# A change to a kernel

A Trainium2 kernel in raw Bass. Each change is traced through the code before it is run; then its result is given, and at the end why.

## The inputs

From the reference program:

~~~python
D_MODEL = 1024
BATCH = 1
SEQ = 256
DEPTH = 1
DEC_BATCH = 1
DEC_SEQ = 1024
PAST_LEN = 256
GRID_W = 64
EPS = 1e-6
D_HY = 512
HY_SHORT = 3
N_BANDS = 8
FILT_EMB = 1 + 2 * N_BANDS
FILT_HID = 64
DECAY_SLOW = -math.log(1e-2) / 1.5
DECAY_FAST = -math.log(1e-2) / 0.3
D_FN = 512
N_FN_GROUPS = 4
FN_GROUP = D_FN // N_FN_GROUPS
D_RG = 1024
N_RG_BLOCKS = 8
RG_BLOCK = D_RG // N_RG_BLOCKS
RG_CONV = 4
RG_C = 8.0
D_FF = -(-8 * D_MODEL // (3 * 256)) * 256
D_IN = 3 * D_HY + D_FN + 2 * D_RG + 3 * D_MODEL
SPLITS = (3 * D_HY, 3 * D_HY + D_FN, 3 * D_HY + D_FN + D_RG, 3 * D_HY + D_FN + 2 * D_RG)
kernel_name = 'hybrid_hyena_fnet_rglru_prefix_step'
_drawn_inputs = setup_inputs
def setup_inputs(seed: int = 0) -> dict:
    key = jax.random.key(seed)
    ks = iter(jax.random.split(key, 48))
    def nrm(shape, scale):
        return jax.random.normal(next(ks), shape, jnp.float32) * scale
    D = D_MODEL
    lam_u = jax.random.uniform(next(ks), (DEPTH, 2, D_RG), jnp.float32, 0.9, 0.999)
    return {
        'x_prompt': nrm((BATCH, SEQ, D), 1.0),
        'x_sample': nrm((DEC_BATCH, DEC_SEQ, D), 1.0),
        'c': nrm((DEC_BATCH, D), 1.0),
        'state_rglru': nrm((DEC_BATCH, DEPTH, 2, D_RG), 0.5),
        'c_ctx': nrm((D,), 1.0),
        'norm1_g': 1.0 + nrm((DEPTH, D), 0.02),
        'norm2_g': 1.0 + nrm((DEPTH, D), 0.02),
        'w_ada': nrm((DEPTH, D, 6 * D), 0.5 * D ** -0.5),
        'b_ada': nrm((DEPTH, 6 * D), 0.01),
        'w_in': nrm((DEPTH, D, D_IN), D ** -0.5),
        'hy_conv_w': nrm((DEPTH, HY_SHORT, 3 * D_HY), HY_SHORT ** -0.5),
        'hy_conv_b': nrm((DEPTH, 3 * D_HY), 0.01),
        'hy_f_w1': nrm((DEPTH, FILT_EMB, FILT_HID), FILT_EMB ** -0.5),
        'hy_f_b1': nrm((DEPTH, FILT_HID), 0.1),
        'hy_f_w2': nrm((DEPTH, FILT_HID, FILT_HID), FILT_HID ** -0.5),
        'hy_f_b2': nrm((DEPTH, FILT_HID), 0.1),
        'hy_f_w3': nrm((DEPTH, FILT_HID, 4 * D_HY), FILT_HID ** -0.5),
        'hy_f_freq': 1.0 + nrm((DEPTH, FILT_HID), 0.1),
        'hy_bias': nrm((DEPTH, 2, D_HY), 0.1),
        'w_a': nrm((DEPTH, D_HY, D), D_HY ** -0.5),
        'w_b': nrm((DEPTH, D_FN, D), D_FN ** -0.5),
        'rg_conv_w': nrm((DEPTH, RG_CONV, D_RG), RG_CONV ** -0.5),
        'rg_conv_b': nrm((DEPTH, D_RG), 0.01),
        'rg_wr': nrm((DEPTH, 2, N_RG_BLOCKS, RG_BLOCK, RG_BLOCK), RG_BLOCK ** -0.5),
        'rg_br': nrm((DEPTH, 2, D_RG), 0.01),
        'rg_wi': nrm((DEPTH, 2, N_RG_BLOCKS, RG_BLOCK, RG_BLOCK), RG_BLOCK ** -0.5),
        'rg_bi': nrm((DEPTH, 2, D_RG), 0.01),
        'rg_lam': jnp.log(lam_u) - jnp.log1p(-lam_u),
        'w_c': nrm((DEPTH, D_RG, D), D_RG ** -0.5),
        'w_o': nrm((DEPTH, D, D), D ** -0.5),
        'w_gu': nrm((DEPTH, D, 2 * D_FF), D ** -0.5),
        'w_down': nrm((DEPTH, D_FF, D), D_FF ** -0.5),
        'final_g': 1.0 + nrm((D,), 0.02),
    }
def setup_inputs(seed=0):
    import zlib
    import numpy as np
    out = dict(_drawn_inputs(seed))
    spreads = {}
    factors = {'state_rglru': 8.0,
     'norm1_g': 3.687,
     'norm2_g': 8.0,
     'rg_br': 29.325,
     'rg_bi': 26.166,
     'final_g': 7.554,
     'rg_conv_b': 6.258}
    for name, (base, spread) in spreads.items():
        noise = np.random.default_rng([zlib.crc32(name.encode()), seed]).standard_normal(out[name].shape)
        drawn = base * np.exp(spread * noise) if base else spread * noise
        out[name] = __import__('jax').numpy.asarray(drawn.astype(out[name].dtype))
    for name, factor in factors.items():
        out[name] = (out[name] * factor).astype(out[name].dtype)
    return out
~~~

## The kernel

This version passes the check below. Parts that the changes do not touch are left out, as marked.

~~~python
import math
from contextlib import ExitStack
import numpy as np
import concourse.bass as bass
from concourse import mybir
F32 = mybir.dt.float32
F32R = mybir.dt.float32r
ALU = mybir.AluOpType
ACT = mybir.ActivationFunctionType
AX_X = mybir.AxisListType.X
P = 128
D = 1024
# ... lines 13 to 16 left out
NT = NL + NC
# ... lines 18 to 29 left out
ADA_FIRST = 8
ROWS_FIRST = ADA_FIRST // 2
# ... lines 32 to 46 left out
R_CONV, R_CONVB, R_BR, R_BI, R_ST = 512, 516, 517, 519, 521
R_ALL = 523
TILES_L1, TILES_L2, TILES_L3 = 16, 16, 24
TILES_A, TILES_C, TILES_O = 4, 8, 8
L2_TILE0 = TILES_L1
L3_TILE0 = L2_TILE0 + TILES_L2
# ... lines 53 to 237 left out
def build_program(nc, dr):
    ctx = ExitStack()
    with ctx:
        def sem(name):
            return ctx.enter_context(nc.semaphore(name))
        def sb(stack, name, shape, dt=F32):
            return stack.enter_context(nc.sbuf_tensor(name, shape, dt))
# ... lines 245 to 247 left out
        st = ExitStack()
# ... lines 249 to 264 left out
        k_bias = sb(ctx, "k_bias", [P, 32])
        sp_w = sb(ctx, "sp_w", [P, 6, 2 * KD])
        sp_pos = sb(ctx, "sp_pos", [P, 2 * KD])
        sp_neg = sb(ctx, "sp_neg", [P, 2 * KD])
        cvec = sb(ctx, "cvec", [P, KD, 2])
        csilu = sb(ctx, "csilu", [P, KD, QUAD])
        banks = ctx.enter_context(nc.psum_tensor("ps", [P, 8 * 512], F32))
        ps = [banks[:, 512 * b:512 * b + 512] for b in range(8)]
        fwd_stack = ExitStack()
        fwd = sb(fwd_stack, "fwd", [P, FH, 3, P])
        filt_ada = sb(fwd_stack, "filt_ada", [P, T])
        h2f = filt_ada[:, 0:HALF_T]
        ada_row = sb(fwd_stack, "ada_row", [P, 512])
        ada_w = [sb(fwd_stack, f"ada_w{s}", [P, KD * 256]) for s in range(2)]
        ident = sb(fwd_stack, "ident", [P, P])
        ada_w += ada_early
        st = ExitStack()
        x_in = sb(st, "x_in", [P, KD, T])
        x_sq_sum = sb(st, "x_sq_sum", [P, T])
        x_sq = [sb(st, f"x_sq{s}", [P, T]) for s in range(2)]
        rstd_ctx = x_sq[1][:, LAT:T]
        f_bias = sb(st, "f_bias", [P, 2])
        u_t = [sb(st, f"u_t{s}", [P, 512]) for s in range(2)]
        rstd_col = sb(st, "rstd_col", [P, 2 * NT])
        rstd_diag = sb(st, "rstd_diag", [P, NT, P])
        f_vec = sb(st, "f_vec", [P, 3])
        f_w1 = sb(st, "f_w1", [FILT_EMB, FILT_HID])
        f_w2 = sb(st, "f_w2", [P, FILT_HID])
        ada_rows = [ada_row] + [sb(st, f"ada_row{r}", [P, 512]) for r in range(1, ROWS_FIRST)]
        st.close()
        st = ExitStack()
        hout = [sb(st, f"hout{s}", [P, T]) for s in range(2)]
        decay = sb(st, "decay", [P, NT, P])
        w3 = sb(st, "w3", [P, 2 * P])
        taps = sb(st, "taps", [P, NT, 2, P])
        tsum = sb(st, "tsum", [P, NT, P])
        kstage = sb(st, "kstage", [P, 2 * FH, P])
        f_a = sb(st, "f_a", [P, 20, P])
        f_t = sb(st, "f_t", [P, 12, P])
        ss_k = sb(st, "ss_k", [P, 2, P])
        taps_sq_b = kstage[:, 0:2 * NT, :]
        st.close()
        st = ExitStack()
        r_b, i_b, a_b = ([sb(st, f"{name}0", [P, T])] for name in ("r_b", "i_b", "a_b"))
# ... lines 309 to 319 stand in the diff
        fn_ch = sb(st, "fn_ch", [P, 4, P])
        fn_t = sb(st, "fn_t", [P, NT, 2, P])
        fn_u = sb(st, "fn_u", [P, NT, P])
        fn_a = sb(st, "fn_a", [P, 20, P])
        fn_c = sb(st, "fn_c", [P, NT, 2, P])
        st.close()
        fn_y = fn_u[:, :, :].rearrange("p n c -> p (n c)")
        fn_tmp = fn_c[:, :, :, :].rearrange("p n d c -> p (n d) c")
        st = ExitStack()
        fwd3 = sb(st, "fwd3", [P, FH, 3, P])
        ident3 = sb(st, "ident3", [P, P])
        inv = sb(st, "inv", [P, FH, 3, P])
        v_b = sb(st, "v_b", [P, T])
        x_b = sb(st, "x_b", [P, T])
        hy_y = sb(st, "hy_y", [P, 20, P])
        g_st = sb(st, "g_st", [P, T])
        z_b = sb(st, "z_b", [P, T])
        sb(st, "under_ztok", [P, 8])
        ztok = sb(st, "ztok", [P, FH, P])
        hy_a = sb(st, "hy_a", [P, 2 * FH, P])
        hy_z = sb(st, "hy_z", [P, 2 * FH, P])
        hy_k = sb(st, "hy_k", [P, 2 * FH, P])
        st.close()
        low_stack = ExitStack()
        z2_hi = sb(low_stack, "z2_hi", [P, 4, T], F32R)
        z2_lo = sb(low_stack, "z2_lo", [P, 4, T], F32R)
        x1 = sb(low_stack, "x1", [P, KD, T])
        st = ExitStack()
        wo_first = [sb(st, "wo_first0", [P, D], F32R)]
        sb(st, "under_side", [P, 136])
        side = [sb(st, f"side{s}", [P, T]) for s in range(2)]
        sb(st, "under_hy_k", [P, 512])
        zraw = [sb(st, f"zraw{s}", [P, T]) for s in range(2)]
        early = ExitStack()
        sb(early, "under_zraw3", [P, 512])
        zraw3 = sb(early, "zraw3", [P, T])
        early.close()
        early = ExitStack()
        wo_first.append(sb(early, "wo_first1", [P, D], F32R))
        early.close()
        sq_end = [sb(st, f"sq_end{s}", [P, 512]) for s in range(2)]
        ident_end = sb(st, "ident_end", [P, P])
        rstd_end = sb(st, "rstd_end", [P, 2 * NT])
# ... lines 363 to 367 left out
        st = ExitStack()
# ... lines 369 to 372 left out
        st = ExitStack()
# ... lines 374 to 391 left out
        rpack_in = [sem(f"rpack_in{s}") for s in range(2)]
        fn_const_in, fn_in, hy_const_in = sem("fn_const_in"), sem("fn_in"), sem("hy_const_in")
# ... lines 394 to 397 left out
        k_stored, zc_stored = sem("k_stored"), sem("zc_stored")
# ... lines 399 to 407 left out
        act_step, dve_step = sem("act_step"), sem("dve_step")
# ... lines 409 to 414 left out
        mod_ready = sem("mod_ready")
        sp_ready = sem("sp_ready")
# ... lines 417 to 429 left out
        xr_ready, xr_used = sem("xr_ready"), sem("xr_used")
        a2_ready = sem("a2_ready")
        m2_ready, root_ready = sem("m2_ready"), sem("root_ready")
        zc_ready, scanned = sem("zc_ready"), sem("scanned")
# ... lines 434 to 453 left out
        ROW_UNIT = tuple(range(5, 5 + ROWS_FIRST))
        TURN_UNIT = 5 + ROWS_FIRST
        u_setup = MixUnits([0] * MIX_BANKS, 6 + ROWS_FIRST)
# ... lines 457 to 491 left out
        def _(sp):
            def load_tile(t, slot):
                sp.dma_start(w_raw[slot][:], stream[t]).then_inc(raw_in[slot], 16)
            def load_ahead(t, slot):
                sp.wait_ge(split_done, t + 1)
                load_tile(t + 2, slot)
            sp.dma_start(feats[:], dr["feats"]).then_inc(filt1_in, 16)
            sp.dma_start(f_w1[:], dr["f_w1"]).then_inc(filt1_in, 16)
            sp.dma_start(f_vec[:], dr["f_vec"]).then_inc(filt_in, 16)
            sp.dma_start(f_w2[:], dr["f_w2"]).then_inc(filt_in, 16)
            sp.dma_start(vec[:], dr["vec"]).then_inc(vec_in, 16)
            sp.dma_start(x_in[:, 0, :], dr["x"][0]).then_inc(x_loaded[0], 16)
            sp.dma_start(cvec[:], dr["cvec"]).then_inc(cvec_in, 16)
            for k in range(1, KD):
                sp.dma_start(x_in[:, k, :], dr["x"][k]).then_inc(x_loaded[k], 16)
            sp.dma_start(ident[:], dr["ident"]).then_inc(ident_in, 16)
            for g in range(ADA_FIRST):
                sp.dma_start(ada_w[g][:], dr["w_ada"][g]).then_inc(ada_in[g], 16)
            load_tile(0, 0)
            load_tile(1, 1)
            sp.dma_start(fwd[:], dr["fwd"]).then_inc(consts_in, 16)
            sp.wait_ge(ada_row_ready, 1)
            for g in range(2):
                sp.dma_start(ada_w[g][:], dr["w_ada"][ADA_FIRST + g]).then_inc(ada_in[g], 16)
            for stored in (k_stored, za_stored, zb_stored, zc_stored, gate_stored, hy_stored[0], hy_stored[1]):
                sp.sem_inc(stored, 16)
            sp.sem_inc(zc_stored, 16)
            sp.wait_ge(h_ready, 3 * KD)
            def load_taps(i):
                sp.dma_start(w3[:], dr["w3"][i]).then_inc(w3_in, 16)
                sp.dma_start(decay[:], dr["decay"][i]).then_inc(decay_in, 16)
            def l1_pass(i, last):
                load_ahead(2 * i + 1, 1)
                if not last:
                    sp.wait_ge(taps_ready, i + 1)
                    load_taps(i + 1)
                sp.wait_ge(hy_conved, 2 * i + 3)
                sp.dma_start(dr["hy_s"][2 * i + 1], hout[1][:]).then_inc(hy_stored[1], 16)
                if not last:
                    load_ahead(2 * i + 2, 0)
                    sp.wait_ge(ada_row_ready, i + (ROWS_FIRST + 1))
                    for g in range(2):
                        sp.dma_start(ada_w[g][:], dr["w_ada"][2 * i + (ADA_FIRST + 2 + g)]).then_inc(ada_in[g], 16)
                    sp.wait_ge(hy_conved, 2 * i + 4)
                    sp.dma_start(dr["hy_s"][2 * i + 2], hout[0][:]).then_inc(hy_stored[0], 16)
# ... lines 537 to 553 stand in the diff
                load_ahead(2 * n + (L2_TILE0 + 1), 1)
                if s:
                    sp.wait_ge(mix_free[u2.bank(FN2_UNIT + 2)], u2.nth(m, FN2_UNIT + 2) + 1)
                    sp.dma_start(dr["zb_s"][m], fn_y).then_inc(zb_stored, 16)
                    sp.wait_ge(zb_stored, 16 * m + 32)
                    if n < KD - 1:
                        sp.dma_start(fn_u[:], dr["hy_s"][m + 13]).then_inc(fn_in, 16)
                    else:
                        sp.dma_start(ident3[:], dr["ident"]).then_inc(hy_const_in, 16)
                        sp.dma_start(fwd3[:], dr["fwd"]).then_inc(hy_const_in, 16)
                        sp.dma_start(inv[:], dr["inv"]).then_inc(hy_const_in, 16)
                        sp.dma_start(v_b[:], dr["hy_s"][0]).then_inc(v_in, 16)
                if n:
                    sp.wait_ge(zc_ready, n + 1)
                if n < KD - 1:
                    sp.dma_start(rpack[1 - s][:], dr["rpack"][n + 1]).then_inc(rpack_in[1 - s], 16)
                if n:
                    sp.wait_ge(zc_stored, 16 * n + 16)
                    sp.dma_start(dr["zc_s"][n - 1], g_ry[1 - s][:]).then_inc(zc_stored, 16)
# ... lines 573 to 578 stand in the diff
                buf, loaded, _, splits = raw_z(n)
                if splits:
                    sp.wait_ge(z_split, splits)
                sp.dma_start(buf[:], src).then_inc(loaded, 16)
            def load_side(n, src):
                if 2 <= n < 10:
                    for b in range(3):
                        sp.wait_ge(*branch_free(n - 2, b))
                elif n >= 10:
                    sp.wait_ge(side_used, n - 9)
                sp.dma_start(side[n % 2][:], src).then_inc(side_in[n % 2], 16)
            z_src = [dr["zb_s"][c] for c in range(4)] + [dr["zc_s"][n] for n in range(8)] + \
                    [dr["za_s"][c] for c in range(4)]
            gate_src = [dr["gate_s"][8 + m] for m in range(8)] + [dr["gate_s"][16 + m] for m in range(8)] + \
                       [dr["gate_s"][m] for m in range(8)]
            def store_gate(c, j):
                for b in range(3):
                    sp.wait_ge(proj_free[b], 6 * c + (L3_TILE0 + j + 2))
                sp.dma_start(dr["gate_s"][6 * c + j], g_st[:]).then_inc(gate_stored, 16)
            def l3_pass(c, first, last):
                t = 6 * c + L3_TILE0
                for order in range(2):
                    load_ahead(t + 3 * order, 3 * order % 2)
                    store_gate(c, 3 * order)
                    if first and order == 0:
                        sp.wait_ge(zc_ready, KD + 1)
                        sp.wait_ge(zc_stored, 16 * KD + 16)
                        sp.dma_start(dr["zc_s"][KD - 1], g_ry[1][:]).then_inc(zc_stored, 16)
                        sp.dma_start(dr["state_out"], fin[:]).then_inc(fin_stored, 16)
                        sp.wait_ge(zc_stored, 16 * (2 + KD))
                    sp.wait_ge(z_ready, 2 * c + (order + 1))
                    sp.dma_start(x_b[:], dr["hy_s"][c + (4 + 4 * order)]).then_inc(xg_in, 16)
                    sp.dma_start(hy_k[:], dr["k_s"][c + 4 * order]).then_inc(k_in, 16)
                    if order == 1 and not last:
                        sp.dma_start(v_b[:], dr["hy_s"][c + 1]).then_inc(v_in, 16)
                    if order == 1 and last:
                        load_z(2, dr["zb_s"][2])
                        load_z(3, dr["zb_s"][3])
                    for g in range(3):
                        j = 3 * order + g
                        if g:
                            load_ahead(t + j, j % 2)
                            store_gate(c, j)
                        if last and order == 1 and g == 1:
# ... lines 623 to 667 left out
        def _(pool):
# ... lines 669 to 672 left out
            for ready in [hy_conved, xr_ready, zc_ready, z_ready] + f_free:
                pool.sem_inc(ready, 1)
            pool.sem_inc(scanned, 2)
# ... lines 676 to 709 left out
        def _(pe):
# ... lines 711 to 734 left out
            def ada_row_unit(units, it, j, slots, loads):
                out, done = mix_unit(units, it, j)
                for n, slot in enumerate(slots):
                    pe.wait_ge(ada_in[slot], loads)
# ... lines 739 to 759 left out
            def row_turn(r):
# ... lines 761 to 767 left out
                if r == ROWS_FIRST - 1:
# ... lines 769 to 807 left out
            def taps_units(units, it, j0, loads):
                pe.wait_ge(w3_in, loads)
# ... lines 810 to 821 left out
            def l1_pass(i, units, it, last):
# ... lines 823 to 835 left out
                ada_turn_unit(units, it, 8, i + (ROWS_FIRST + 1), 0, 512)
# ... lines 837 to 845 left out
            def fnet_channels(c):
                pe.wait_ge(fn_const_in, 32)
                pe.wait_ge(fna_ready, c + 1)
                for j in range(5):
                    out, done = mix_unit(u2, c, FN1_UNIT + j)
                    for s in range(2):
# ... lines 852 to 860 left out
                        for n, (place, m) in enumerate(terms):
                            ins = mm(o, fn_a[:, place, :], fn_ch[:, m:m + 2, :], start=n == 0,
                                     stop=n == len(terms) - 1)
                    ins.then_inc(done, 1)
            def fnet_tokens(c):
                for j in range(5):
                    pe.wait_ge(mix_free[u2.bank(FN1_UNIT + j)], u2.nth(c, FN1_UNIT + j) + 1)
                for j in range(3):
                    out, done = mix_unit(u2, c, FN2_UNIT + j)
                    for f in range(4 * j, min(4 * j + 4, NT)):
                        for part in range(2):
                            ins = mm(out[:, (f % 4) * P:(f % 4 + 1) * P], fn_c[:, f, part, :],
                                     fn_t[:, f, part, :], start=part == 0, stop=part == 1)
                    ins.then_inc(done, 1)
            def l2_pair(m, first):
                for s in range(2):
                    n = 2 * m + s
                    if not (first and s == 0):
                        projection_tile(2 * n + L2_TILE0, 0)
                    if s == 1:
                        fnet_tokens(m)
                    projection_tile(2 * n + (L2_TILE0 + 1), 1)
                    pe.wait_ge(xr_ready, n + 2)
                    pe.wait_ge(rpack_in[s], 16 * m + 16)
                    for j in range(12):
                        out, done = mix_unit(u2, m, RG_UNIT[s] + j)
                        a, e, _ = PIECES[j % 3]
                        mm(out[:, 0:e - a], rpack[s][:, (j // 3) * P:(j // 3 + 1) * P], xr[:, a:e],
# ... lines 889 to 1088 left out
        def _(act):
# ... lines 1090 to 1110 left out
            def take_row(r):
                src, free = take_mix(u_setup, 0, ROW_UNIT[r])
                own(fn(ada_rows[r][:, :], src[:, :], ACT.Copy))
                act.sem_inc(free, 1)
                act.sem_inc(ada_row_ready, 1)
# ... lines 1116 to 1127 left out
            act.sem_inc(free, 1)
            act.sem_inc(rms_ready, 1)
# ... lines 1130 to 1172 left out
                for b, (a, e, seq) in enumerate(PIECES):
                    src, free = take_proj(use, b)
                    at = PAD_CTX if seq else PAD_LAT + a
                    fn(dst[:, at:at + e - a], src[:, 0:e - a], ACT.Copy).then_inc(free, 1)
            def taps_squares(i):
                act.wait_ge(taps_ready, i + 1)
                act.wait_ge(k_stored, 16 * i + 16)
                fn(taps_sq_b, taps[:, :, :, :].rearrange("p n d c -> p (n d) c"), ACT.Square).then_inc(taps_sq, 1)
            def take_k(units, it, unit, j, imag):
                src, free = take_mix(units, it, unit)
                base = FH * imag + 4 * j
                fn(kstage[:, base:base + 4, :].rearrange("p a c -> p (a c)"), src, ACT.Copy).then_inc(free, 1)
            def l1_pass(i, units, it, last):
                conv_base(2 * i + 1, 1)
                src, free = take_mix(units, it, 0)
                act.wait_ge(mod_ready, i + ROWS_FIRST)
                own(fn(ada_row[:, :], src[:, :], ACT.Copy))
                act.sem_inc(free, 1)
                act.sem_inc(ada_row_ready, 1)
                act.wait_ge(ss_ready, i + 1)
                for j in range(3):
                    take_k(units, it, 1 + j, j, 0)
                if not last:
                    conv_base(2 * i + 2, 0)
                else:
                    act.wait_ge(rin_zero, 1)
                    into_padded(L2_TILE0 + 1, rin)
                src, free = take_mix(units, it, 4)
                fn(k_root[:, bass.ds(i, 1), :], src[:, 0:4].unsqueeze(1), ACT.Sqrt, bias=eps[:, 0:1]).then_inc(free, 1)
                for j in range(3):
                    take_k(units, it, 5 + j, j, 1)
                for j in (1, 2, 3, 5, 6, 7):
                    mix_taken(units, it, j)
                act.sem_inc(k_ready, 1)
                if not last:
                    taps_squares(i + 1)
                own.restart()
            conv_base(0, 0)
            taps_squares(0)
            with act.Fori(0, 7) as i:
                l1_pass(i, u1, i, False)
            l1_pass(7, u1_last, 0, True)
            act.wait_ge(sp_ready, 1)
# ... lines 1216 to 1221 stand in the diff
                    src, free = take_mix(u2, c, FN1_UNIT + j)
                    fn(fn_c[:, 2 * j:2 * j + 2, :, :].rearrange("p a b c -> p (a b c)"), src[:, 0:512],
                       ACT.Copy).then_inc(free, 1)
            def take_fnet_tokens(c):
                for j in range(3):
                    src, free = take_mix(u2, c, FN2_UNIT + j)
                    if j < 2:
                        dst = fn_y[:, 0:LAT].rearrange("p (f k) -> p k f", k=NL)[:, 4 * j:4 * j + 4, :]
                        src = src[:, 0:512].rearrange("p (k f) -> p k f", k=4)
                    else:
                        for q in range(2):
                            mix_taken(u2, c, FN2_UNIT + q)
                        dst = fn_y[:, LAT:T].rearrange("p (f k) -> p k f", k=NC)
                        src = src[:, 0:256].rearrange("p (k f) -> p k f", k=2)
                    fn(dst, src, ACT.Copy).then_inc(free, 1)
            def l2_pair(m, first):
                for s in range(2):
                    n = 2 * m + s
                    if not (first and s == 0):
                        act.wait_ge(xr_ready, n + 1)
                        into_padded(2 * n + (L2_TILE0 + 1), rin)
                    if s == 1:
                        take_fnet_tokens(m)
                    act.wait_ge(zc_stored, 16 * n + 16)
                    for b, (a, e, _) in enumerate(PIECES):
                        src, free = take_proj(2 * n + (L2_TILE0 + 2), b)
                        fn(g_ry[s][:, a:e], src[:, 0:e - a], ACT.Gelu_apprx_tanh).then_inc(free, 1)
                    for q in range(2):
                        act.wait_ge(hy_stored[q], 16 * (1 + TILES_L1 // 2))
                    for j in range(12):
                        d, which = j // 6, j // 3 % 2
                        a, e, _ = PIECES[j % 3]
                        if j % 6 == 0:
                            act.wait_ge(scanned, 2 * n + (d + 1))
                        src, free = take_mix(u2, m, RG_UNIT[s] + j)
                        bias = (R_BR, R_BI)[which] + d
                        fn((r_b, i_b)[which][d][:, a:e], src[:, 0:e - a], ACT.Sigmoid,
                           bias=rpack[s][:, bias:bias + 1]).then_inc(free, 1)
                    for d in range(2):
                        for j in range(3):
                            mix_taken(u2, m, RG_UNIT[s] + 6 * d + j)
                        if d == 0:
                            act.wait_ge(zc_ready, n + 1)
# ... lines 1265 to 1282 left out
            def l3_pass(c, first, last):
                for order in range(2):
# ... lines 1285 to 1292 left out
                    if order == 0:
                        act.wait_ge(xr_ready, 1 + KD)
# ... lines 1295 to 1456 left out
        def _(dve):
# ... lines 1458 to 1464 left out
            def mix_taken(units, it, j):
                dve.wait_ge(mix_free[units.bank(j)], units.nth(it, j) + 1)
            def proj_taken(use):
                for b in range(3):
                    dve.wait_ge(proj_free[b], use + 1)
            dve.wait_ge(filt_in, 32)
            ts(f_bias[:, :], f_vec[:, 0:2], f_vec[:, 2:3], None, ALU.mult).then_inc(f_bias_set, 1)
            def sum_square(k):
                dve.wait_ge(sq_ready, k + 1)
                if k >= 2:
                    dve.wait_ge(x_sq_summed, k - 1)
                tt(x_sq_sum[:], x_sq_sum[:], x_sq[k % 2][:], ALU.add).then_inc(x_sq_summed, 1)
            def reduce_angle(layer):
                for j in range(2):
                    mix_taken(u_setup, 0, FILT_UNIT[2 * layer + j])
                x, n = arg[:, :], turns[:, :]
                own(ts(n, x, 1.0 / (2 * math.pi), ROUND, ALU.mult, ALU.add))
                own(ts(n, n, ROUND, None, ALU.subtract))
                for part in TWO_PI:
                    own(stt(x, n, -part, x, ALU.mult, ALU.add))
                ts(x, x, PI_BELOW, -PI_BELOW, ALU.min, ALU.max).then_inc(arg_ready, 1)
            def softplus(part):
                w = [sp_w[:, n, :] for n in range(6)]
                if part == 0:
                    dve.wait_ge(vec_in, 16)
                    lam = vec[:, V_LAM:V_LAM + 16]
                    own(ts(w[0], lam, -1.0, None, ALU.mult))
                    own(tt(w[1], lam, w[0], ALU.min))
                    own(ts(w[0], w[0], 0.0, None, ALU.max))
                    dve.sem_inc(sp_ready, 1)
                if part == 1:
                    dve.wait_ge(sp_act, 1)
                    own(ts(w[3], w[2], 1.0, None, ALU.add))
                    dve.sem_inc(sp_ready, 1)
                    own(ts(w[5], w[3], 1.0, None, ALU.subtract))
                    own(ts(sp_pos[:], w[5], 0.0, None, ALU.is_equal))
                    own(tt(w[5], w[5], sp_pos[:], ALU.add))
                    own(nc.vector.reciprocal(w[5], w[5]))
                if part == 2:
                    dve.wait_ge(sp_act, 2)
                    own(tt(w[4], w[4], sp_pos[:], ALU.add))
                    own(tt(w[4], w[4], w[5], ALU.mult))
                    own(tt(w[4], w[4], w[2], ALU.mult))
# ... lines 1508 to 1513 stand in the diff
            dve.wait_ge(rms_ready, 1)
            own(nc.vector.reciprocal(rstd_col[:, :], rstd_col[:, :]))
            dve.wait_ge(ident_in, 16)
            tt(rstd_diag[:, :, :], ident[:, :].unsqueeze(1).to_broadcast([P, NT, P]),
               rstd_col[:, :].rearrange("p (t s) -> p t s", s=2)[:, :, 0:1].to_broadcast([P, NT, P]),
               ALU.mult).then_inc(diag_ready, 1)
            def ada_add(units, it, j, group, n):
                src, free = take_mix(units, it, j)
                tt(mod[:, bass.ds(2 * group, n), :], src[:, 0:2 * n].rearrange("p (a b) -> p a b", a=n),
                   vec[:, bass.ds(2 * group + V_BADA, n)].unsqueeze(2).to_broadcast([P, n, 2]),
                   ALU.add).then_inc(free, 1)
                dve.wait_ge(free, units.nth(it, j) + 1)
                dve.sem_inc(mod_ready, 1)
            reduce_angle(1)
            for p in range(2):
                a, e, _ = PIECES[p]
                dve.wait_ge(proj_done[p], 1)
                for k in range(KD):
                    dve.wait_ge(x_loaded[k], 16)
                    own.add(tt(x_in[:, k, a:e], x_in[:, k, a:e], ps[p], ALU.mult))
                own.settle()
                dve.sem_inc(proj_free[p], 1)
            dve.wait_ge(vec_in, 16)
            src, free = take_mix(u_setup, 0, TURN_UNIT)
            own(tt(mod[:, 0:4 * ROWS_FIRST, :], src[:, 0:8 * ROWS_FIRST].rearrange("p (a b) -> p a b", b=2),
                   vec[:, V_BADA:V_BADA + 4 * ROWS_FIRST].unsqueeze(2).to_broadcast([P, 4 * ROWS_FIRST, 2]), ALU.add))
            dve.sem_inc(free, 1)
            dve.sem_inc(mod_ready, ROWS_FIRST)
            def norm_scale(gain, scale_chunk):
                for s in range(2):
                    own(stt(norm_a[:, :, s], mod[:, scale_chunk:scale_chunk + KD, s], 1.0,
                            vec[:, gain:gain + KD], ALU.add, ALU.mult))
            def norm_piece(p, x, root, u_at, shift_chunk, made, rounded, ready):
                a, e, seq = PIECES[p]
                for k in range(KD + 1):
                    if k < KD:
                        if KD * p + k >= 2:
                            dve.wait_ge(ready, KD * p + k - 1)
                        stt(u_at(k, a, e), x[:, k, a:e], norm_a[:, k, seq:seq + 1], root, ALU.mult,
                            ALU.mult).then_inc(made, 1)
                    if k:
                        dve.wait_ge(rounded, KD * p + k)
                        stt(h_lo[:, k - 1, a:e], u_at(k - 1, a, e), mod[:, shift_chunk + k - 1, seq:seq + 1],
                            h_hi[:, k - 1, a:e].bitcast(F32), ALU.add, ALU.subtract).then_inc(ready, 1)
            norm_scale(V_N1, KD)
            dve.sem_inc(norm_ready, 1)
# ... lines 1560 to 1587 left out
            def conv_sides(tile, s):
# ... lines 1589 to 1598 left out
                for b in range(3):
                    dve.sem_inc(proj_free[b], 1)
                dve.sem_inc(hy_conved, 1)
            def depthwise(out, src, taps_at, bias, count, left, last_sem):
                for a, e, seq in SEQS:
                    at = (PAD_CTX if seq else PAD_LAT) - left
                    own.add(ts(out[:, a:e], src[:, at:at + e - a], taps_at(0), bias, ALU.mult, ALU.add))
                own.settle()
                for k in range(1, count):
                    for a, e, seq in SEQS:
                        at = (PAD_CTX if seq else PAD_LAT) - left + k
                        own.add(stt(out[:, a:e], src[:, at:at + e - a], taps_at(k), out[:, a:e],
                                    ALU.mult, ALU.add))
                    own.settle()
                dve.sem_inc(last_sem, 1)
            def first_stage(src, dst, tmp):
                out = spectrum_places(dst)
                real_dft_even(bf, places(src, P), places(tmp, P), out)
                real_dft_odd(bf, places(src, P), places(tmp, P), out)
                real_dft_context(bf, places(src, P, NL), out)
                own.settle()
            def make_taps(units, it, j0, loads):
                dve.wait_ge(decay_in, loads)
                for j in range(5):
                    src, free = take_mix(units, it, j0 + j)
                    for s in range(2):
                        tile = 2 * j + s
                        ins = tt(taps[:, tile, :, :], src[:, 256 * s:256 * s + 256].rearrange("p (d c) -> p d c", d=2),
                                 decay[:, tile, :].unsqueeze(1).to_broadcast([P, 2, P]), ALU.mult)
                        if s == 0:
                            own(ins)
                    ins.then_inc(free, 1)
                for j in range(5):
                    mix_taken(units, it, j0 + j)
                own(nc.vector.memset(taps[0:1, 0, 1, :], 0.0))
                own(nc.vector.memset(taps[0:1, NL, 1, :], 0.0))
                dve.sem_inc(taps_ready, 1)
            def l1_pass(i, units, it, last):
                conv_sides(2 * i + 1, 1)
                sum_squares(i)
                own(tt(tsum[:, :, :], taps[:, :, 0, :], taps[:, :, 1, :], ALU.subtract))
                for j in range(3):
                    dve.wait_ge(mix_done[units.bank(1 + j)], units.nth(it, 1 + j) + 1)
                first_stage(tsum, f_a, f_t)
                dve.sem_inc(fa_ready, 1)
                if not last:
# ... lines 1645 to 1655 stand in the diff
                dve.sem_inc(rin_zero, 1)
            def sum_squares(i):
                dve.wait_ge(taps_sq, i + 1)
                sq = taps_sq_b
                own.loose(tt(sq[:, 0:8, :], sq[:, 0:8, :], sq[:, 8:16, :], ALU.add))
                own.loose(tt(sq[:, 16:18, :], sq[:, 16:18, :], sq[:, 18:20, :], ALU.add))
                own.loose(tt(sq[:, 0:4, :], sq[:, 0:4, :], sq[:, 4:8, :], ALU.add))
                own.loose(tt(ss_k[:, 1, :], sq[:, 16, :], sq[:, 17, :], ALU.add))
                own(tt(sq[:, 0:2, :], sq[:, 0:2, :], sq[:, 2:4, :], ALU.add))
                own(tt(ss_k[:, 0, :], sq[:, 0, :], sq[:, 1, :], ALU.add))
                dve.sem_inc(ss_ready, 1)
            def even_stage():
                own(tt(tsum[:, :, :], taps[:, :, 0, :], taps[:, :, 1, :], ALU.add))
                first_stage(tsum, f_a, f_t)
                dve.sem_inc(fa_ready, 1)
            conv_sides(0, 0)
            make_taps(u_taps, 0, 0, 16)
            even_stage()
            own.restart()
            with dve.Fori(0, 7) as i:
                l1_pass(i, u1, i, False)
            l1_pass(7, u1_last, 0, True)
            for part in range(3):
                softplus(part)
            mix_taken(u1_last, 0, 4)
            roots = k_root[:, :, :]
            own(tt(k_bias[:].rearrange("p (n s) -> p n s", s=4), roots,
                   vec[:, V_HB:V_HB + 8].unsqueeze(2).to_broadcast([P, 8, 4]), ALU.mult))
            own(nc.vector.reciprocal(k_scale[:], roots.rearrange("p n s -> p (n s)")))
            own.restart()
            def fnet_first_stage(c):
                dve.wait_ge(fn_in, 16 * c + 16)
                out = spectrum_places(fn_a)
                real_dft_even(bf, places(fn_u, P), places(fn_tmp, P), out)
                bf.add(fn_a[:, 9, :], fn_u[:, NL, :], fn_u[:, NL + 1, :])
# ... lines 1691 to 1701 stand in the diff
                own(nc.vector.memset(r_b[d][:, first:first + 1], 1.0))
                own(tt(i_b[d][:], r_b[d][:], i_b[d][:], ALU.mult))
                for a, e, seq in SEQS:
                    step = slice(a, e) if d == 0 else (slice(e - 1, a - 1, -1) if a else slice(e - 1, None, -1))
                    start = 0.0 if seq else rpack[s][:, R_ST + d:R_ST + d + 1]
                    own.add(nc.vector.tensor_tensor_scan(t_b[d][:, step], a_b[d][:, step], i_b[d][:, step],
                                                         start, ALU.mult, ALU.add))
                own.settle()
                dve.sem_inc(scanned, 1)
            def l2_pair(m, last):
                for s in range(2):
                    n = 2 * m + s
                    if s and not last:
                        fnet_first_stage(m + 1)
                    for d in range(2):
                        for j in range(3):
                            mix_taken(u2, m, RG_UNIT[s] + 6 * d + 3 + j)
                        own.add(tt(i_b[d][:], i_b[d][:], xr[:], ALU.mult))
                        dve.wait_ge(a2_ready, 2 * n + (d + 1))
                        stt(r_b[d][:], r_b[d][:], 1.0, t_b[d][:], ALU.add, ALU.mult).then_inc(m2_ready, 1)
                    own.settle()
                    dve.sem_inc(xr_used, 1)
                    scan_part(n, s, 0)
                    if not (last and s):
                        conv_chunk(n + 1, 1 - s, 16 * m + 16 * (s + 1))
                    scan_part(n, s, 1)
                    own.add(nc.vector.tensor_copy(fin[:, bass.ds(n, 1), 0], t_b[0][:, T - 1:T]))
                    own.add(nc.vector.tensor_copy(fin[:, bass.ds(n, 1), 1], t_b[1][:, LAT:LAT + 1]))
                    own.settle()
                    own(tt(t_b[0][:], t_b[0][:], t_b[1][:], ALU.add))
                    proj_taken(2 * n + (L2_TILE0 + 2))
# ... lines 1733 to 1739 stand in the diff
                l2_pair(m, False)
            l2_pair(KD // 2 - 1, True)
            def split_z(n):
                at = Z_ORDER.index(n)
                if n == 3:
                    dve.wait_ge(z_split, at)
                dve.wait_ge(zhi_ready, at + 1)
                if 4 <= n < 12:
                    hi, lo = h_hi[:, n - 4, :], h_lo[:, n - 4, :]
                else:
                    hi, lo = z2_hi[:, n % 12, :], z2_lo[:, n % 12, :]
                tt(lo, raw_z(n)[0][:], hi.bitcast(F32), ALU.subtract).then_inc(z_split, 1)
            def l3_pass(c, last):
                for order in range(2):
                    j0 = 14 * order
                    spectrum = spectrum_places(hy_a)
                    for j in range(2):
                        mix_taken(u3, c, j0 + j)
                    real_dft_even(bf, places(ztok, P), places(hy_y, P), spectrum)
                    mix_taken(u3, c, j0 + 2)
                    real_dft_context(bf, places(ztok, P, NL), spectrum)
                    own.settle()
                    dve.sem_inc(hya_ready, 1)
                    real_dft_odd(bf, places(ztok, P), places(hy_y, P), spectrum)
                    own.settle()
                    dve.sem_inc(hya_ready, 1)
                    dve.wait_ge(k_in, 32 * c + 16 * (order + 1))
                    for n, (_, at) in enumerate(BLOCKS):
                        mix_taken(u3, c, j0 + 3 + 2 * n)
                        mix_taken(u3, c, j0 + 4 + 2 * n)
                        re, im = hy_z[:, 0:FH, :][:, at, :], hy_z[:, FH:2 * FH, :][:, at, :]
                        k_re, k_im = hy_k[:, 0:FH, :][:, at, :], hy_k[:, FH:2 * FH, :][:, at, :]
                        rr, ii, ir = ztok[:, 0:4, :], ztok[:, 4:8, :], ztok[:, 8:12, :]
                        own.add(tt(ii, im, k_im, ALU.mult))
                        own.add(tt(ir, im, k_re, ALU.mult))
                        own(tt(rr, re, k_re, ALU.mult))
                        own.add(tt(im, re, k_im, ALU.mult))
                        own.settle()
                        own.add(tt(re, rr, ii, ALU.subtract))
                        own.add(tt(im, im, ir, ALU.add))
                        own.settle()
                        if n:
                            dve.sem_inc(y_ready, 1)
# ... lines 1783 to 1806 left out
                    dve.sem_inc(z_ready, 1)
# ... lines 1808 to 1978 left out
def dft_constants():
# ... lines 1980 to 1992 left out
    fn_ch = np.stack([np.sin(angle), np.cos(angle), -np.sin(angle), -np.cos(angle)], axis=1)
    fn_t = np.zeros((P, NT, 2, P))
    for m in range(NT):
# ... lines 1996 to 1998 left out
        fn_t[:, m] = np.stack([np.cos(angle), np.sin(angle)], axis=1) / np.sqrt(length * P)
    return [a.astype(np.float32) for a in (fwd, inv, fn_ch, fn_t)]
# ... lines 2001 to 2017 left out
def kernel(x_prompt, x_sample, c, state_rglru, c_ctx, norm1_g, norm2_g, w_ada, b_ada, w_in,
# ... lines 2019 to 2023 left out
    fwd, inv, fn_ch, fn_t = dft_constants()
# ... lines 2025 to 2053 left out
    rpack = np.concatenate([mats, vectors], axis=2)
    w3 = np.asarray(hy_f_w3)[0].reshape(FILT_HID, 2, 2, CH, P).transpose(1, 3, 0, 2, 4).reshape(8, FILT_HID, 2 * P)
    arrays = {
# ... lines 2057 to 2062 left out
        "rpack": rpack,
# ... lines 2064 to 2073 left out
        "fn_ch": fn_ch,
        "fn_t": fn_t,
# ... lines 2076 to 2078 left out
    dr = {k: nc.dram_tensor(f"in_{k}", v.shape, F32, kind="ExternalInput").ap() for k, v in arrays.items()}
    for name, shape in (("y", (P, KD, T)), ("state_out", (P, KD, 2))):
        dr[name] = nc.dram_tensor(f"out_{name}", shape, F32, kind="ExternalOutput").ap()
    for name, shape in SCRATCH:
        dr[name] = nc.dram_tensor(f"scratch_{name}", shape, F32).ap()
# ... lines 2084 to 2088 left out
~~~

## The check

Each version is built for the chip and then run in the instruction-level simulator with its race detector on. The run must end, and the outputs must be finite and agree with the reference within bounds. A version can fail by a data race, a semaphore race, a deadlock, NaN or inf, wrong values, a read of memory that it has not written, or a refusal by the build. The simulator fills memory that was never written with NaN and refuses most reads of bytes that still belong to an earlier tile.

## Change 1, to the kernel above

~~~diff
--- before.py
+++ after.py
@@ -309,11 +309,13 @@
         rin = sb(st, "rin", [P, PAD_T])
         g_ry = [sb(st, "g_ry0", [P, T])]
         xr = sb(st, "xr", [P, T])
-        rpack = [sb(st, f"rpack{s}", [P, R_ALL]) for s in range(2)]
+        for s in range(2):
+            sb(st, f"under_r_b{s}", [P, R_ALL])
         for buf, name in ((r_b, "r_b"), (i_b, "i_b"), (a_b, "a_b")):
             buf.append(sb(st, f"{name}1", [P, T]))
         t_b = [sb(st, f"t_b{d}", [P, T]) for d in range(2)]
         g_ry.append(sb(st, "g_ry1", [P, T]))
+        rpack = [sb(st, f"rpack{s}", [P, R_ALL]) for s in range(2)]
         st.close()
         fwd_stack.close()
         st = ExitStack()
@@ -537,17 +539,13 @@
                 sp.wait_ge(k_ready, i + 1)
                 sp.dma_start(dr["k_s"][i], kstage[:]).then_inc(k_stored, 16)
             load_taps(0)
+            sp.dma_start(rpack[0][:], dr["rpack"][0]).then_inc(rpack_in[0], 16)
             load_ahead(0, 0)
             sp.wait_ge(hy_conved, 2)
             sp.dma_start(dr["hy_s"][0], hout[0][:]).then_inc(hy_stored[0], 16)
             with sp.Fori(0, 7) as i:
                 l1_pass(i, False)
             l1_pass(7, True)
-            sp.wait_ge(mod_ready, ROWS_FIRST + 8)
-            sp.wait_ge(k_stored, 16 * 9)
-            sp.dma_start(rpack[0][:], dr["rpack"][0]).then_inc(rpack_in[0], 16)
-            sp.dma_start(fn_ch[:], dr["fn_ch"]).then_inc(fn_const_in, 16)
-            sp.dma_start(fn_t[:], dr["fn_t"]).then_inc(fn_const_in, 16)
             def l2_chunk(n):
                 m, s = n // 2, n % 2
                 load_ahead(2 * n + L2_TILE0, 0)
@@ -573,6 +571,9 @@
             for s in range(2):
                 sp.wait_ge(hy_stored[s], 16 * (1 + TILES_L1 // 2))
             sp.dma_start(fn_u[:], dr["hy_s"][12]).then_inc(fn_in, 16)
+            sp.dma_start(fn_ch[:], dr["fn_ch"]).then_inc(fn_const_in, 16)
+            sp.dma_start(fn_t[:], dr["fn_t"]).then_inc(fn_const_in, 16)
+            sp.wait_ge(k_stored, 16 * 9)
             for n in range(KD):
                 l2_chunk(n)
             def load_z(n, src):
@@ -1216,6 +1217,7 @@
             fn(sp_w[:, 2, :], sp_w[:, 1, :], ACT.Exp).then_inc(sp_act, 1)
             act.wait_ge(sp_ready, 2)
             fn(sp_w[:, 4, :], sp_w[:, 3, :], ACT.Ln).then_inc(sp_act, 1)
+            act.wait_ge(sp_ready, 3)
             act.wait_ge(k_stored, 16 * 9)
             def take_fnet_channels(c):
                 for j in range(5):
@@ -1508,6 +1510,7 @@
                     own(tt(w[4], w[4], w[0], ALU.add))
                     own(ts(sp_pos[:], w[4], RG_C, None, ALU.mult))
                     own(ts(sp_neg[:], w[4], -RG_C, None, ALU.mult))
+                    dve.sem_inc(sp_ready, 1)
             for k in range(1, KD):
                 sum_square(k)
             reduce_angle(0)
@@ -1645,11 +1648,17 @@
                     conv_sides(2 * i + 2, 0)
                 else:
                     zero_edges()
+                    conv_chunk(0, 0, 16)
                 ada_add(units, it, 8, 2 * i + ADA_FIRST, 4)
                 if not last:
                     make_taps(units, it, 9, 16 * i + 32)
                     even_stage()
                 own.restart()
+            def conv_chunk(n, s, loads):
+                proj_taken(2 * n + (L2_TILE0 + 1))
+                dve.wait_ge(rpack_in[s], loads)
+                depthwise(xr, rin, lambda k: rpack[s][:, R_CONV + k:R_CONV + k + 1],
+                          rpack[s][:, R_CONVB:R_CONVB + 1], 4, 2, xr_ready)
             def zero_edges():
                 for a, e in ((0, PAD_LAT), (PAD_LAT + LAT, PAD_CTX), (PAD_CTX + CTX, PAD_T)):
                     own(nc.vector.memset(rin[:, a:e], 0.0))
@@ -1691,11 +1700,6 @@
                 bf.sub(fn_a[:, 10, :], fn_u[:, NL, :], fn_u[:, NL + 1, :])
                 own.settle()
                 dve.sem_inc(fna_ready, 1)
-            def conv_chunk(n, s, loads):
-                proj_taken(2 * n + (L2_TILE0 + 1))
-                dve.wait_ge(rpack_in[s], loads)
-                depthwise(xr, rin, lambda k: rpack[s][:, R_CONV + k:R_CONV + k + 1],
-                          rpack[s][:, R_CONVB:R_CONVB + 1], 4, 2, xr_ready)
             def scan_part(n, s, d):
                 dve.wait_ge(root_ready, 2 * n + (d + 1))
                 first = LAT if d == 0 else T - 1
@@ -1733,7 +1737,6 @@
                     own(tt(g_ry[s][:], t_b[0][:], g_ry[s][:], ALU.mult))
                     dve.sem_inc(zc_ready, 1)
                     own.restart()
-            conv_chunk(0, 0, 16)
             fnet_first_stage(0)
             own.restart()
             with dve.Fori(0, KD // 2 - 1) as m:
~~~

### Trace

1. The hunks in order.
   - Allocation: two `under_r_b` placeholders of `R_ALL` take the old `rpack` places, and `rpack` moves behind `g_ry1`.
   - SP: `rpack[0]` is loaded after `load_taps(0)`. The `mod_ready` wait goes. `fn_ch`/`fn_t` loads and the `k_stored` wait move behind the `fn_u` load.
   - ACT: new wait `sp_ready` >= 3.
   - DVE softplus: a third `sp_ready` increment.
   - DVE `l1_pass`: the last pass calls `conv_chunk(0, 0, 16)` before `ada_add`. The definition moves up, and the old call before `fnet_first_stage(0)` goes.

2. Where does `rpack` lie? F is the start of `fwd`, with T=1280, NT=10 and FH=12 (from `FH * imag + 4 * j`, j<3). `fwd_stack` takes 18432+5120+2048+16384+512 = 42496 B, so the three `st` groups start at F+42496 = B. In the L2 group r_b0, i_b0 and a_b0 end at B+15360. `rin` is slightly over 5120 B (`PAD_T` is left out; 5144 is taken). `g_ry0`, `xr`, 4184 B of placeholders, 15360, 10240 and 5120 follow. `rpack[0]` starts near B+65648 and `rpack[1]` ends near B+69832. The placeholders keep every other address.

3. Does the early load hit the L1 group? 10240+5120+1024+10240+5120+12288+10240+6144+1024 = 61440, below B+65648. No overlap.

4. Does it hit the setup group? `x_in` to `rstd_diag` ends at about B+65624; `f_vec`, `f_w1`, `f_w2` and `ada_rows[1..3]` follow, so `rpack` lies on weights and rows. SP first passes `sp.wait_ge(h_ready, 3 * KD)`. DVE produces h only after `reduce_angle(0)`, `reduce_angle(1)` and `take_mix(u_setup, 0, TURN_UNIT)`, behind the PE reads of both weights and all rows. The Trainium skill's TensorE page says matmuls complete in program order. Closed.

5. Does it hit L3? `hy_k` runs from F+98848 to F+111136 and `rpack` from about F+108144 to F+112328: a new overlap. The load of `hy_k` follows `sp.wait_ge(zc_ready, KD + 1)`. Pool gives 1 and the eight chunks 8, so 9 means chunk 7 has finished its PE, ACT and DVE uses of `rpack`. `zraw1` and `zraw3` overlap too; the printed `load_z(3, ...)` stands in the last L3 pass. Other end loads are left out.

6. Can `fn_ch`/`fn_t` overwrite `fwd` too soon? They span F to F+12288, and `fn_u` reaches F+17408, all inside `fwd`. SP ends `l1_pass(7)` with `k_ready` >= 8, which ACT raises after `mix_taken` of units 1-3 and 5-7, so PE has finished with `fwd`. `fn_a` reaches into `ada_row` and `ada_w0`. Its writer, DVE, has already passed the last `ada_add`, whose input depends on the row turn and ada matmuls. The lost `mod_ready` wait guarded no fn load here.

7. May DVE write `xr` in pass 7? `xr` lies near B+25624 to B+30744, over the ends of `taps` and `tsum`; `kstage` starts at B+31744. ACT's squares of `taps` were waited on by `taps_sq` in `sum_squares(7)`. `tsum` is read only by DVE in `first_stage`, which ends with `own.settle()`. Closed.

8. Can the call deadlock? `proj_taken(17)` wants 18 on each `proj_free`. ACT supplies it in `into_padded(L2_TILE0 + 1, rin)`, needing `rin_zero` (already given), K units 1-3 and `mod_ready` 11 (4 plus passes 0-6). DVE has supplied `ss_ready` and both `fa_ready` steps. Weight tile 16 was loaded by `load_ahead(14, 0)` at i=6. The PE lines are left out, but `l2_pair` skips tile 16 first time, so it is projected in L1. ACT takes it before units 4-7, where `conv_base` sits otherwise. `rpack_in[0]` has its 16 independently.

9. Counts: `xr_ready` is 1 from Pool and 2 after this call. PE at n=0 wants 2; ACT before refilling `rin` at n=1 wants 2; chunk 1 makes 3. `rpack_in[1]` gets 16 at n=0; `rpack[0]` is reloaded at n=1 after `zc_ready` 2. All agree, with one conv per chunk.

10. `xr_ready` no longer implies finished softplus. Are `sp_pos`/`sp_neg` safe for ACT? The new increment follows `own(ts(sp_neg...))`, and ACT waits for 3. DVE part 2 needs only `sp_act` 2, raised by Ln before that wait, so no cycle forms. The same wait orders ACT's L2 writes over `f_t` and `taps` after DVE's L1 work. `k_stored` 144 still guards `kstage` on ACT.

11. Is `conv_chunk` defined in time? It is bound before `l1_pass(7, ...)` runs, and `depthwise` and `proj_taken` stand earlier. The `own` steps stay before `own.restart()`. Closed.

12. No fault is found. The riskiest access is the early DMA into `rpack[0]` over setup weights, closed by `sp.wait_ge(h_ready, 3 * KD)`; next is `hy_k` over `rpack`, closed by `zc_ready` 9. Unseen PE order and end loads leave some risk. The forecast is a pass.

Verdict before the run: it passes the check (chance of passing: 86 in 100).

### Result

The version passed the check. It also gave the right result on a Trainium2 chip.

## Why change 1 passed

A near version failed with a data race:

~~~text
RaceCondition: Single-core race (core 0)
READ(sp_neg) without proper synchronization with prior op WRITE(sp_neg) which is DVE instruction #962, but this READ is only synchronized with DVE instructions through #952.
Prior Instruction I-9650 : DVE TensorScalarPtr wait:S[dve_step]>=13 out=[dt.float32@sp_neg_set:[[16, 128], [1, 16]]] in=[dt.float32@sp_w_set+64:[[96, 128], [1, 16]], -8] op0=AluOpType.mult reverse0=False op1=AluOpType.bypass reverse1=False apply_transpose=False is_tensor_scalar_addr=False is_scalar_tensor_tensor=False is_tensor_tensor_scan=False negate_second_output=False  update:S[dve_step]++1
[cut]
~~~

From that version to this one:

~~~diff
--- before.py
+++ after.py
@@ -1218,4 +1218,5 @@
             act.wait_ge(sp_ready, 2)
             fn(sp_w[:, 4, :], sp_w[:, 3, :], ACT.Ln).then_inc(sp_act, 1)
+            act.wait_ge(sp_ready, 3)
             act.wait_ge(k_stored, 16 * 9)
             def take_fnet_channels(c):
@@ -1510,4 +1511,5 @@
                     own(ts(sp_pos[:], w[4], RG_C, None, ALU.mult))
                     own(ts(sp_neg[:], w[4], -RG_C, None, ALU.mult))
+                    dve.sem_inc(sp_ready, 1)
             for k in range(1, KD):
                 sum_square(k)
~~~

The easiest break is moving `conv_chunk(0, 0, 16)` ahead of the softplus. Before the change, chunk 0's `xr_ready` came from DVE after all three `softplus(part)` calls. PE waits for that count with `pe.wait_ge(xr_ready, n + 2)`, and ACT takes PE's gate outputs, so ACT inherited an order after the writes of `sp_pos` and `sp_neg`. With the convolution inside the last `l1_pass`, the same count can be reached before softplus has run. ACT's own `sp_ready` 2 covers DVE only through the write of `w[3]` in part 1, since DVE raises it there, before the rest of part 1 and all of part 2.

The near version lacked exactly the third `sp_ready` step. Its message names a READ of `sp_neg` against DVE instruction #962, a multiply by -8, which is `own(ts(sp_neg[:], w[4], -RG_C, None, ALU.mult))`; the reader was synchronized only through #952. The reading instruction is cut from the message, and its lines are left out. ACT is the likely reader, because the cure is a wait on ACT.

Here `dve.sem_inc(sp_ready, 1)` follows the `own` write and `act.wait_ge(sp_ready, 3)` precedes every ACT `l2_pair`; only the copy of the first L2 tile into `rin`, in the last `l1_pass`, comes before it. The deciding rule is from the code and the message: a cross-engine read needs a wait that covers the write.

The early `rpack[0]` load is held by `sp.wait_ge(h_ready, 3 * KD)`.

The trace in hindsight. The forecast was right. Step 10 decided it: it saw that `xr_ready` "no longer implies finished softplus" and closed this with the count of 3, which the near version's race confirms. Step 12, however, ranks the `rpack[0]` load and `hy_k` as riskiest.

Step 7 is false in "over the ends of `taps` and `tsum`": with its own addresses `xr` ends at B+30744 and `tsum` at B+31744, so the last 1000 B of `tsum` are untouched. Its closing reasons still hold.

Step 10's ACT writes "over `f_t`" rest on left-out lines; printed ACT writes do reach `taps`, through `g_ry[0]`. Step 2 takes an assumed `PAD_T`, and step 8 leans on unseen PE lines. The pass settles the unseen PE order and end loads for this run.

To carry over. When a producer's signal is moved earlier on its engine, list the other writes that used to precede it and whose readers relied on it only indirectly, and check that each is still behind a wait, direct or through another engine, that covers the last of those writes.
